# A change to a kernel

A Trainium2 kernel in raw Bass. Each change is traced through the code before it is run; then its result is given, and at the end why.

## The inputs

From the reference program:

~~~python
D_MODEL = 2048
BATCH = 1
SEQ = 256
DEPTH = 2
GRID_W = 64
CTX_LEN = 256
HD = 64
H_A = 8
D_A = H_A * HD
H_B = 12
HKV_B = 4
D_B = H_B * HD
KV_B = HKV_B * HD
H_C = 6
NOPE_C = 128
ROPE_DIM = 64
QK_C = NOPE_C + ROPE_DIM
V_C = 128
D_C = H_C * V_C
Q_LORA = 768
KV_LORA = 512
D_MIX = D_A + D_B + D_C
N_IN = 3 * D_A + D_B + 2 * KV_B + Q_LORA + KV_LORA + ROPE_DIM + D_MIX
NA_ROWS = 8
NA_COLS = 16
SW_WINDOW = 128
SW_BLOCK = 128
Q_BLOCK = 128
ROPE_BASE = 10000.0
ADA_SCALE = 0.5
EPS = 1e-6
NEG_INF = -1e30
DEPTH_2 = 1
MEM_LEN = 256
SG_CHUNK = 128
SG_GROUPS = 8
SG_WIDTH = D_MODEL // 2
SG_GROUP_DIM = SG_WIDTH // SG_GROUPS
GLA_HEADS = 4
GLA_DK = D_MODEL // 2
GLA_DV = D_MODEL
GLA_HEAD_K = GLA_DK // GLA_HEADS
GLA_HEAD_V = GLA_DV // GLA_HEADS
GLA_GATE_RANK = 16
GLA_TAU = 16.0
GLA_CHUNK = 64
GLA_LOG_DECAY_MIN = -1.0
XA_HEADS = 4
XA_HEAD_DIM = 128
XA_WIDTH = XA_HEADS * XA_HEAD_DIM
D_FF = 5632
CONV_WIDTH = 3
_drawn_inputs = setup_inputs
def setup_inputs(seed=0):
    out = dict(first_inputs(seed))
    for name, value in second_inputs(seed + 1).items():
        if name != "x":
            out[name + "_2"] = value
    return out
def setup_inputs(seed=0):
    import zlib
    import numpy as np
    out = dict(_drawn_inputs(seed))
    spreads = {}
    factors = {'norm_w': 8.0,
     'b_ada': 8.0,
     'qn_a': 8.0,
     'kn_a': 8.0,
     'rpb_a': 8.0,
     'qn_b': 8.0,
     'kn_b': 8.0,
     'sink_b': 8.0,
     'qa_norm': 8.0,
     'kva_norm': 8.0,
     'w_qb': 2.855,
     'qn_c': 8.0,
     'kn_c': 8.0,
     'sg_ln_b_2': 64.0,
     'ffn_conv_b_2': 31.608,
     'pre_norm_mix_2': 7.51,
     'sg_ln_g_2': 8.0,
     'sg_b_2': 8.0,
     'gla_w_gate2_2': 8.0,
     'gla_b_gate_2': 24.45,
     'gla_norm_g_2': 8.0,
     'post_norm_mix_2': 8.0,
     'pre_norm_xa_2': 8.0,
     'mem_norm_g_2': 8.0,
     'post_norm_xa_2': 8.0,
     'pre_norm_ffn_2': 8.0,
     'post_norm_ffn_2': 8.0}
    for name, (base, spread) in spreads.items():
        noise = np.random.default_rng([zlib.crc32(name.encode()), seed]).standard_normal(out[name].shape)
        drawn = base * np.exp(spread * noise) if base else spread * noise
        out[name] = __import__('jax').numpy.asarray(drawn.astype(out[name].dtype))
    for name, factor in factors.items():
        out[name] = (out[name] * factor).astype(out[name].dtype)
    return out
~~~

## The kernel

This version passes the check below. Parts that the changes do not touch are left out, as marked.

~~~python
from contextlib import ExitStack
import concourse.bass as bass
from concourse import mybir
F32 = mybir.dt.float32
F32R = mybir.dt.float32r
I32 = mybir.dt.int32
ACT = mybir.ActivationFunctionType
ALU = mybir.AluOpType
AX_X = mybir.AxisListType.X
P = 128
D = 2048
KT = D // P
# ... lines 13 to 15 left out
HD = 64
H_A, H_B, HKV_B, H_C = 8, 12, 4, 6
# ... lines 18 to 24 left out
SC64 = HD ** -0.5
# ... lines 26 to 36 left out
C_ID, C_FLIP, C_COS, C_SIN, C_MA, C_MB, C_TRI, C_BLK, C_SGM = (
# ... lines 38 to 56 left out
class Link:
# ... lines 58 to 63 left out
    def flat(self):
        self.n, self.k = self.n + self.k, 0
    def begin(self, i, start, per):
        self.off = i * per - start * per
    def end(self, iters, per):
        assert self.k == per, (self.k, per)
        self.n, self.k, self.off = self.n + iters * per, 0, 0
def run(eng, n, body, peel=0, link=None, per=0):
    def one(i):
        if link:
            link.flat()
        body(i)
        if link:
            link.flat()
    first, peel = (peel, peel) if peel >= 0 else (0, -peel)
    for i in range(min(first, n)):
        one(i)
    left = n - peel
    if left == 1:
        one(peel)
    elif left > 1:
        if link:
            link.flat()
        with eng.Fori(peel, n) as i:
            if link:
                link.begin(i, peel, per)
            body(i)
        if link:
            link.end(left, per)
def build(nc, A, out, xs):
    ds = bass.ds
    ctx = ExitStack()
    with ctx:
# ... lines 97 to 107 left out
        CN = place("consts", C_N)
        VT = place("vec_t", 116)
        BAT = place("b_ada_t", 96)
        HG = place("head_gain", 16)
        SCT = place("silu_c_t", 32).rearrange("p (s k) -> p k s", s=2)
        SC4 = place("silu_c_split", 64, F32R).rearrange("p (k x) -> p k x", k=KT)
        ADA = place("ada_t", LAYERS * 96).rearrange("p (l f s) -> p l f s", l=LAYERS, s=2)
        AMUL = place("norm_mul", 32).rearrange("p (s k) -> p s k", s=2)
# ... lines 116 to 122 left out
        RI = place("head_rinv", 4 * 35).rearrange("p (t n) -> p t n", t=4)
        SQC = place("c_sums", 8).rearrange("p (t n) -> p t n", t=4)
        RC = place("c_rinv", 8).rearrange("p (t n) -> p t n", t=4)
        NM = place("neg_max", 2)
        SUM = place("exp_sum", 2)
# ... lines 128 to 137 left out
        F = place("f_arena", 24832)
# ... lines 139 to 159 left out
        STQ = F[:, E0 + 6144:E0 + 6656].rearrange("p (t n) -> p t n", t=4)
        STK = F[:, E0 + 6656:E0 + 7168].rearrange("p (t n) -> p t n", t=4)
        QTA, KTA = F[:, E0 + 7168:E0 + 7680], F[:, E0 + 7680:E0 + 8192]
        STB = F[:, E0:E0 + 2048].rearrange("p (j t n) -> p j t n", j=4, t=4)
# ... lines 164 to 177 left out
        ident = CN[:, C_ID:C_ID + P]
        ones = F[:, E0 + 1024:E0 + 1024 + P]
        PS = ctx.enter_context(nc.psum_tensor("ps", [P, 8, NB], F32))
# ... lines 181 to 212 left out
        for l in range(LAYERS):
# ... lines 214 to 220 left out
            phase(f"c{l}", H_C, blk("P", A["w_qb"][l], 3, 2, 0, QK_C) + blk("P", A["w_kvb"][l], 2, 2, 0, 2 * NOPE))
# ... lines 222 to 259 left out
        SQ1 = [32 + sum(W1T[:b]) for b in range(9)]
        acc("win0", [4] * 8)
        acc("kpe0", [1])
        acc("c0", [4] * H_C)
# ... lines 264 to 267 left out
        acc("c1", [4] * H_C)
# ... lines 269 to 276 left out
        def acc_at(name, b, per=1, sub=0):
            if isinstance(b, int):
                return AC[name][b * per + sub]
            f1, d1, p1 = AC[name][per + sub]
            f2, d2, p2 = AC[name][2 * per + sub] if 2 * per + sub < len(AC[name]) else (None,) * 3
# ... lines 282 to 284 left out
        def need_free(st, ti):
            f, _, (pf, pt) = st
            if isinstance(pf, int) and pf + pt == 0:
# ... lines 288 to 316 left out
        UN, un = {}, [0]
        def units(name, n):
            UN[name] = un[0]
            un[0] += n
        for l in range(LAYERS):
# ... lines 322 to 324 left out
            units(f"c{l}", H_C * T)
# ... lines 326 to 333 left out
        stage_ready, qk_tr, qk_ready = sem("stage_ready"), sem("qk_tr"), sem("qk_ready")
        s_done, max_ready, exp_done = sem("s_done"), sem("max_ready"), sem("exp_done")
        t_done, pt_ready, o_done, o_evac = sem("t_done"), sem("pt_ready"), sem("o_done"), sem("o_evac")
# ... lines 337 to 389 left out
        CVT = F[:, 7168:7520].rearrange("p (w f) -> p w f", w=4)
# ... lines 391 to 395 left out
        def _(sp):
            for name in order:
                ph = PH[name]
                def body(i, ph=ph):
                    for j, (kind, kts, cols, src) in enumerate(ph.src):
# ... lines 401 to 411 left out
                        elif isinstance(i, int) and i == 0:
# ... lines 413 to 424 left out
                run(sp, ph.iters, body, peel=1)
# ... lines 426 to 503 left out
        def act_hi(act, ph, i, j):
# ... lines 505 to 507 left out
            if not (isinstance(s, int) and s < SPLIT_SLOTS):
# ... lines 509 to 550 left out
        def pe_ada(pe, ph, i, j, ci, n):
            pe.wait_ge(lo_ready, ph.s(i, j) + 1)
            if ci == 0 and not (isinstance(n, int) and n == 0):
# ... lines 554 to 569 left out
        def dve_ada_bias(dve, l, b, n):
            dve.wait_ge(ada_tr, n + 1)
            bias = BAT[:, ds(48 * l + 4 * b, 4)].unsqueeze(2).broadcast_to([P, 4, 2])
            nc.vector.tensor_tensor(ADA[:, l, ds(4 * b, 4), :], ADAP, bias, ALU.add).then_inc(ada_free, 1)
# ... lines 574 to 582 left out
        def pe_units(pe, nb, US, S, V, vdim, PB, PT):
            n = len(US)
            for k in range(n + 2):
# ... lines 586 to 589 left out
                if 1 <= k <= n:
                    u = k - 1
                    pe.wait_ge(exp_done, nb + u + 1)
                    if u:
                        pe.wait_ge(pt_ready, nb + u)
                    for q in range(len(US[u][1])):
                        tr = nc.tensor.transpose(PS[:, 6, q * P:q * P + P], PB[:, u % 2, q * P:q * P + P], ident)
                    tr.then_inc(t_done, 1)
                if k >= 2:
                    u = k - 2
                    pe.wait_ge(pt_ready, nb + u + 1)
                    if u:
                        pe.wait_ge(o_evac, nb + u)
                    kts = US[u][1]
                    for q, kt in enumerate(kts):
                        mm = nc.tensor.matmul(PS[:, 7, 0:vdim], PT[:, u % 2, q * P:q * P + P], V(u, kt),
                                              start=(q == 0), stop=(q == len(kts) - 1))
                    mm.then_inc(o_done, 1)
        def act_units(act, nb, US, PB, PT, sink=None):
            n = len(US)
            for k in range(n + 1):
                if k < n:
                    w = len(US[k][1]) * P
                    act.wait_ge(max_ready, nb + k + 1)
                    ins = nc.scalar.activation(PB[:, k % 2, 0:w], PS[:, 4 + k % 2, 0:w], ACT.Exp,
                                               bias=NM[:, k % 2:k % 2 + 1], accum_out=SUM[:, k % 2:k % 2 + 1])
                    if sink is not None:
                        ins = nc.scalar.activation(ES[:, k % 2:k % 2 + 1], sink(k), ACT.Exp, bias=NM[:, k % 2:k % 2 + 1])
                    ins.then_inc(exp_done, 1)
                if k >= 1:
                    u = k - 1
# ... lines 621 to 629 stand in the diff
                    b = bias(k) if bias else None
                    if b is not None:
                        sl, ap = b
                        L(nc.vector.tensor_tensor(PS[:, 4 + k % 2, sl], PS[:, 4 + k % 2, sl], ap, ALU.add))
                    mx = nc.vector.tensor_reduce(NM[:, k % 2:k % 2 + 1], PS[:, 4 + k % 2, 0:w], AX_X, ALU.max, negate=True)
                    if nsink is not None:
                        L(mx)
                        mx = nc.vector.tensor_tensor(NM[:, k % 2:k % 2 + 1], NM[:, k % 2:k % 2 + 1], nsink(k), ALU.min)
                    mx.then_inc(max_ready, 1)
                if 1 <= k <= n:
                    u = k - 1
                    q = u % 2
                    dve.wait_ge(exp_done, nb + u + 1)
                    if nsink is not None:
                        L(nc.vector.tensor_tensor(SUM[:, q:q + 1], SUM[:, q:q + 1], ES[:, q:q + 1], ALU.add))
                    L(nc.vector.reciprocal(RS[:, u % 4:u % 4 + 1], SUM[:, q:q + 1]))
                if k >= 2:
                    u = k - 2
                    dve.wait_ge(o_done, nb + u + 1)
                    nc.vector.tensor_scalar(dest(u), PS[:, 7, 0:vdim], RS[:, u % 4:u % 4 + 1], None,
                                            ALU.mult).then_inc(o_evac, 1)
        def attn_links(US, bias, sink):
            return sum((2 if sink else 0) + 1 + (1 if bias and bias(k) is not None else 0) for k in range(len(US)))
# ... lines 653 to 665 left out
        def _(pe):
# ... lines 667 to 672 left out
            def tr_tiles(src, T):
                return [lambda b, t=t: nc.tensor.transpose(PS[:, b, t * P:t * P + P], src(t), ident) for t in range(T)]
# ... lines 675 to 677 left out
            def vrow(v, k, o):
                return lambda b: nc.tensor.transpose(PS[:, b, o:o + k], VR[0:k, v, :], ident[0:k, 0:k])
# ... lines 680 to 682 left out
            for name, n, before in (("ada0", 2, 0), ("ada0b", 6, 2)):
                def ada_body(i):
                    for j in range(8):
                        pe_ada(pe, PH[name], i, j, j, before + i)
                        if j == 1 and not (isinstance(i, int) and i == 0):
                            pe_ada_turn(pe, before + i - 1)
                run(pe, n, ada_body, peel=1)
                pe_ada_turn(pe, before + n - 1)
            ada_n = [8]
            for l in range(LAYERS):
# ... lines 693 to 706 left out
                if l == 0:
                    def win_body(i):
                        st = acc_at("win0", i)
                        for c in range(8):
                            pe_block_part(pe, ph, i, S8, c, 2, NB, x1, range(4), st)
                            if c == 1 and not (isinstance(i, int) and i == 0):
                                pe_ada_turn(pe, ada_n[0] + i - 1)
                        for c in range(8):
                            pe_ada(pe, ph, i, 8 + c, c, ada_n[0] + i)
                    run(pe, 8, win_body, peel=1)
                    ada_n[0] += 8
                    pe_ada_turn(pe, ada_n[0] - 1)
                else:
                    for b in range(8):
                        pe_block(pe, ph, b, S8, 2, NB, x1, range(W1T[b]), AC["win1"][b])
                pe_narrow(pe, PH[f"kpe{l}"], ROPE, XT1, AC[f"kpe{l}"][0])
                if l == 0:
                    pe.wait_ge(ada_free, ada_n[0])
                f, _, _ = AC[f"kpe{l}"][0]
                pe.wait_ge(acc_free, f + 1)
                group(TRN[f"kpe{l}"][0], [lambda b, t=t: nc.tensor.transpose(
                    PS[:, b, t * ROPE:t * ROPE + ROPE], KPT[:, t * P:t * P + P], ident[0:ROPE, 0:ROPE]) for t in range(4)])
                pe.wait_ge(tr_free, TRN[f"kpe{l}"][0] + 1)
                US = a_units(T)
# ... lines 731 to 740 stand in the diff
                        hh, t = US[k][0]
                        r = slice(64 * hh, 64 * hh + 64)
                        kr = krange(t)
                        yield nc.tensor.matmul(PS[:, 4 + k % 2, 0:kr.stop - kr.start], QTA[r, t * P:t * P + P],
                                               KTA[r, kr], start=True, stop=True)
                    pe_units(pe, UN[f"a{l}"] + i * len(US), US, S,
                             lambda u, kt: U[:, kt, ds(VA + i * 128 + 64 * US[u][0][0], 64)], HD, PBUF, PTB)
                run(pe, 4, a_body)
                UB = b_units(T)
                def b_body(i):
                    pe.wait_ge(stage_ready, 6 * l + 4 + i + 1)
                    for j in range(4):
                        for t in range(T if j < 3 else 4):
                            tr = nc.tensor.transpose(PS[:, 4 + j, t * P:t * P + P], STB[:, j, t, :], ident)
                        tr.then_inc(qk_tr, 1)
                    pe.wait_ge(qk_ready, 40 * l + 8 + 4 * i + 4)
                    def S(k):
                        j, hh, t = UB[k][0]
                        r = slice(64 * hh, 64 * hh + 64)
                        kr = krange(t)
                        yield nc.tensor.matmul(PS[:, 4 + k % 2, 0:kr.stop - kr.start], QKB[r, j, t * P:t * P + P],
                                               QKB[r, 3, kr], start=True, stop=True)
                    pe_units(pe, UN[f"b{l}"] + i * len(UB), UB, S,
                             lambda u, kt: U[:, kt, ds(VB + i * 128 + 64 * UB[u][0][1], 64)], HD, PBUF, PTB)
                run(pe, 2, b_body)
                pe.wait_ge(o_evac, UN[f"b{l}"] + 2 * len(UB))
                pe.wait_ge(lat_ready, l + 1)
                for k in range(10):
                    col = CQ + k * P
                    group(TRN[f"cq{l}"][0] + k, tr_tiles(lambda t: U[:, t, col:col + P], T if k < 6 else 4))
# ... lines 771 to 777 stand in the diff
                        kts, cols = ph.src[j][1], ph.src[j][2]
                        X, o, kn = (CQT, 0, 6) if j < 2 else (CKVT, QK_C, 4)
                        mm = None
                        for t in range(4):
                            if j == 0:
                                pe.wait_ge(acc_free, need_free(st, t))
                            if j < 2 and t >= T:
                                continue
                            for kk in range(kts):
                                k = (j % 2) * kts + kk
                                mm = nc.tensor.matmul(PS[:, t, o:o + cols], X[:, k, t * P:t * P + P],
                                                      RAW[:, ph.raw_slot(j), kk * cols:(kk + 1) * cols],
                                                      start=(k == 0), stop=(k == kn - 1))
# ... lines 791 to 796 stand in the diff
                        for t in range(T if j < 2 else 4):
                            src = (CS[:, t, lo:lo + n] if j < 2 else CS[:, t, QK_C:QK_C + NOPE] if j == 2
                                   else KRC[:, t, :])
                            tr = nc.tensor.transpose(PS[0:n, 4 + j, t * P:t * P + P], src, ident)
                        tr.then_inc(qk_tr, 1)
                    pe.wait_ge(qk_ready, 40 * l + 16 + 4 * i + 4)
                    def S(k):
                        t = UC[k][0][0]
                        kr = krange(t)
                        o = PS[:, 4 + k % 2, 0:kr.stop - kr.start]
                        yield nc.tensor.matmul(o, QKC[:, 0, t * P:t * P + P], QKC[:, 2, kr], start=True, stop=False)
                        yield nc.tensor.matmul(o, QKC[0:ROPE, 1, t * P:t * P + P], QKC[0:ROPE, 3, kr],
# ... lines 809 to 815 stand in the diff
                    if l == 0:
                        for c in range(8):
                            pe_block_part(pe, ph, b, S8, c, 2, NB, x1, range(T), AC["z0"][b])
                            if c == 1 and b:
                                pe_ada_turn(pe, ada_n[0] + b - 1)
                        for c in range(8):
                            pe_ada(pe, ph, b, 8 + c, c, ada_n[0] + b)
                    else:
                        pe_block(pe, ph, b, S8, 2, NB, x1, range(T), AC["z1"][b])
                if l == 0:
                    ada_n[0] += 4
                    pe_ada_turn(pe, ada_n[0] - 1)
                    pe.wait_ge(ada_free, ada_n[0])
                pe.wait_ge(z_used, 16 * l + 4 * T)
                for k in range(KT):
                    group(TRN[f"y{l}"][0] + k, tr_tiles(lambda t: U[:, t, ocol(k):ocol(k) + P], T))
                ng = 8 if l == 0 else 4
                for k in range(ng):
# ... lines 834 to 839 left out
                if l == 0:
                    def wout_body(i):
                        st = acc_at("wout0", i)
                        for c in range(8):
                            pe_block_part(pe, ph, i, S8, c, 2, NB, x1, range(4), st)
                            if c == 1 and not (isinstance(i, int) and i == 0):
# ... lines 846 to 848 left out
                    run(pe, 4, wout_body, peel=1)
                    ada_n[0] += 4
                    pe_ada_turn(pe, ada_n[0] - 1)
                else:
                    run(pe, 4, lambda i: pe_block(pe, PH["wout1"], i, S8, 2, NB, x1, range(2), acc_at("wout1", i)))
# ... lines 854 to 857 left out
            run(pe, 4, lambda i: pe_block(pe, PH["uv"], i, S8, 2, NB, hT, range(2), acc_at("uv", i)))
            pe.wait_ge(sg_in, 64)
            pe.wait_ge(tr_free, TRN["sgw"][0])
            for k in range(2):
                group(TRN["sgw"][0] + k, [lambda b, g=g: nc.tensor.transpose(
                    PS[:, b, (g % 4) * P:(g % 4) * P + P], SGWR[:, g, :], ident) for g in range(4 * k, 4 * k + 4)])
# ... lines 864 to 876 left out
            run(pe, 4, ma_body)
            pe_narrow(pe, PH["glr"], GR, [HT[:, 0], HT[:, 1]], AC["glr"][0])
            def qkvo_body(i):
                pe_block(pe, PH["qkvo"], i, S8, 2, NB, hT, range(2), acc_at("qkvo", i))
                if isinstance(i, int) and i == 0:
# ... lines 882 to 887 left out
            run(pe, 12, qkvo_body, peel=1)
            pe.wait_ge(tr_free, TRN["gl"][0] + 4)
            pe.wait_ge(gl_a, 1)
            def gla_body(i):
# ... lines 892 to 898 left out
                for t in range(2):
                    for d in range(2):
                        tr = nc.tensor.transpose(PS[:, 6, (2 * t + d) * P:(2 * t + d + 1) * P],
                                                 BCS[:, t, GK + d * P:GK + d * P + P], ident)
                tr.then_inc(gl_dec, 1)
                pe.wait_ge(gl_qk, 3 * i + 2)
                for X, b in ((QIN, 7), (KIN, 0)):
                    for d in range(2):
                        for t in range(2):
                            tr = nc.tensor.transpose(PS[:, b, (2 * d + t) * P:(2 * d + t + 1) * P],
                                                     X[:, t, d * P:d * P + P], ident)
                    tr.then_inc(gl_tr, 1)
# ... lines 911 to 940 left out
            run(pe, GH, gla_body)
# ... lines 942 to 948 left out
            run(pe, 4, mb_body)
# ... lines 950 to 956 left out
            run(pe, 4, lambda i: pe_block(pe, PH["wo2"], i, S8, 2, NB, hT, range(2), acc_at("wo2", i)))
# ... lines 958 to 966 left out
            for h in range(XH):
                group(TRN["qkx"][0] + h, [lambda b, q=q, h=h: nc.tensor.transpose(
                    PS[:, b, q * P:q * P + P], (QX if q < 2 else KX)[:, q % 2, h * XD:h * XD + XD], ident)
# ... lines 970 to 975 left out
            pe_units(pe, UN["x"], XU, SX, lambda u, kt: VX[:, kt, XU[u][0][0] * XD:XU[u][0][0] * XD + XD], XD, PBX, PTX)
            pe.wait_ge(o_evac, UN["x"] + len(XU))
# ... lines 978 to 983 left out
            run(pe, 2, xo_body)
# ... lines 985 to 989 left out
            group(TRN["conv"][0], [lambda b, w=w: nc.tensor.transpose(
                PS[:, b, 2 * FT * w:2 * FT * w + 2 * FT], VRC[0:2 * FT, w, :], ident[0:2 * FT, 0:2 * FT])
# ... lines 992 to 995 left out
            def up_body(i):
                for b in range(2):
                    for c in range(8):
                        j = 8 * b + c
                        pe.wait_ge(lo_ready, ph.s(i, j) + 1)
                        for f in (2 * (c // 4), 2 * (c // 4) + 1):
                            if c % 4 == 0 and not (isinstance(i, int) and i == 0):
# ... lines 1003 to 1013 left out
            run(pe, 11, up_body, peel=1)
# ... lines 1015 to 1020 left out
            run(pe, 2, dn_body)
        @block.scalar
        def _(act):
# ... lines 1024 to 1027 left out
            def to_split(name, n, tmp, w, scale=None, bias=None):
                n0, s0 = TRN[name]
                for k in range(n):
# ... lines 1031 to 1035 left out
                    if scale is None:
                        nc.scalar.copy(dst, src).then_inc(tr_free, 1)
                    else:
                        nc.scalar.activation(dst, src, ACT.Copy, scale=scale(k)).then_inc(tr_free, 1)
# ... lines 1040 to 1045 left out
            def sums(name, src, T, junk, scale_dst=None):
# ... lines 1047 to 1050 left out
                if scale_dst is not None:
                    act.wait_ge(rinv_ready, m + 1)
                    for t in range(T):
                        ins = nc.scalar.activation(scale_dst[:, t], src[:, t], ACT.Copy, scale=RINV[:, t:t + 1])
# ... lines 1055 to 1058 left out
            def hi_loop(ph, js, evac, peel=1, last=True):
                def body(i):
                    for q, j in enumerate(js):
# ... lines 1062 to 1065 left out
                        elif q == 0 and evac and not (isinstance(i, int) and i == 0):
                            evac(i - 1)
                run(act, ph.iters, body, peel=peel)
                if evac and last and len(js) <= 8:
                    evac(ph.iters - 1)
            def evac_to(name, ph, j, T, dst, fn=ACT.Copy):
# ... lines 1072 to 1081 left out
            nc.scalar.mul(HG[:, 0:2], PS[:, 4, 384:386], SC64)
            nc.scalar.copy(HG[:, 2:4], PS[:, 4, 386:388])
            nc.scalar.mul(HG[:, 4:6], PS[:, 4, 388:390], SC192)
            nc.scalar.copy(HG[:, 6:16], PS[:, 4, 390:400])
# ... lines 1086 to 1088 left out
            for l in range(LAYERS):
# ... lines 1090 to 1100 left out
                for t in range(2):
                    ins = nc.scalar.activation(X4[:, t], X4[:, t], ACT.Copy, scale=RINV[:, t:t + 1])
# ... lines 1103 to 1107 left out
                for k in range(KT):
# ... lines 1109 to 1112 left out
                    for st in range(2):
                        ins = nc.scalar.activation(TMP[:, s % 2, 256 * st:256 * st + 256],
                                                   PS[:, 4 + (n0 + k) % 4, 256 * st:256 * st + 256], ACT.Identity,
                                                   scale=AMUL[:, st, k:k + 1], bias=ADA[:, l, k, st:st + 1])
# ... lines 1117 to 1125 left out
                if l == 0:
                    def win_body(i):
                        for q in S16:
                            act_hi(act, ph, i, q)
                            if q > 8 and q % 2:
                                t = (q - 9) // 2
                                u_evac(i, t, 4, None if isinstance(i, int) and i == 0 else 4 * i + t - 3)
                    run(act, 8, win_body, peel=1)
# ... lines 1134 to 1143 left out
                act.wait_ge(ada_free, 16)
                gemm_wait(act, AC[f"kpe{l}"][0], 0, 1, ph, 0, 0)
                nc.scalar.copy(KPT, PS[0:ROPE, 0, :]).then_inc(acc_free, 1)
                def kpe(b):
                    v = b[:, 0:4 * ROPE].rearrange("p (t n) -> p t n", t=4)
                    nc.scalar.activation(SQK, v, ACT.Square).then_inc(ss_ready, 1)
                    return nc.scalar.copy(U[:, :, KPE:KPE + ROPE], v)
                copies(TRN[f"kpe{l}"][0], kpe)
                root(f"u{l}", RI[:, :, 0:34], RI[:, :, 0:34])
                act.wait_ge(rinv_ready, NI[f"u{l}"] + 1)
                for t in range(4):
                    if t < T:
                        nc.scalar.activation(U[:, t, CQ:CQ + Q_LORA], U[:, t, CQ:CQ + Q_LORA], ACT.Copy,
                                             scale=RI[:, t, 32:33])
                    ins = nc.scalar.activation(U[:, t, CKV:CKV + KV_LORA], U[:, t, CKV:CKV + KV_LORA], ACT.Copy,
                                               scale=RI[:, t, 33:34])
                ins.then_inc(lat_ready, 1)
                US = a_units(T)
# ... lines 1162 to 1170 stand in the diff
                def b_body(i):
                    for j in range(4):
                        act.wait_ge(qk_tr, 40 * l + 8 + 4 * i + j + 1)
                        w = P * (T if j < 3 else 4)
                        nc.scalar.copy(QKB[:, j, 0:w], PS[:, 4 + j, 0:w]).then_inc(qk_ready, 1)
                    def sink(k):
                        j, hh, _ = UB[k][0]
                        return GB[:, l, ds(256 + 6 * i + 3 * hh + j, 1)]
                    act_units(act, UN[f"b{l}"] + i * len(UB), UB, PBUF, PTB, sink)
                run(act, 2, b_body)
                for k in range(10):
                    w = P * (T if k < 6 else 4)
                    dst = CQT[:, k, 0:w] if k < 6 else CKVT[:, k - 6, 0:w]
                    v = 96 + 6 * l + k if k < 6 else 108 + 4 * l + k - 6
                    copies(TRN[f"cq{l}"][0] + k, lambda b: nc.scalar.activation(
                        dst, b[:, 0:w], ACT.Copy, scale=VT[:, v:v + 1]))
                ph = PH[f"c{l}"]
# ... lines 1188 to 1193 stand in the diff
                        else:
                            act.wait_ge(plain_used, ph.p(i, 3) + 1)
                        o = 0 if t < T else QK_C
                        nc.scalar.copy(CS[:, t, o:448], PS[:, t, o:448]).then_inc(acc_free, 1)
                    act.wait_ge(acc_free, st[0] + 4)
                    squares([(JUNKC, CS[:, t, 0:QK_C], SQC[:, t, 0:1]) for t in range(T)]
                            + [(JUNKC[:, 0:NOPE], CS[:, t, QK_C:QK_C + NOPE], SQC[:, t, 1:2]) for t in range(4)], c_raw)
                    act.wait_ge(c_ms, 6 * l + i + 1)
                    nc.scalar.activation(RC, SQC, ACT.Sqrt).then_inc(c_rt, 1)
                    for j in range(4):
                        act.wait_ge(qk_tr, 40 * l + 16 + 4 * i + j + 1)
                        w, n = P * (T if j < 2 else 4), (NOPE if j % 2 == 0 else ROPE)
                        if j % 2 == 0:
                            ins = nc.scalar.activation(QKC[:, j, 0:w], PS[:, 4 + j, 0:w], ACT.Copy,
                                                       scale=HG[:, 4 + j + l:5 + j + l])
                        else:
                            ins = nc.scalar.copy(QKC[0:n, j, 0:w], PS[0:n, 4 + j, 0:w])
                        ins.then_inc(qk_ready, 1)
                    act_units(act, UN[f"c{l}"] + i * len(UC), UC, PBC, PTC)
                run(act, H_C, c_body, link=L, per=T + 3)
# ... lines 1214 to 1243 left out
            def sig_loop(name, js):
# ... lines 1245 to 1254 left out
                run(act, 4, body, peel=0)
# ... lines 1256 to 1269 left out
            def log_exp():
                L(nc.scalar.activation(LA, LA, ACT.Exp, scale=-1.0))
            def log_ln():
                nc.scalar.activation(LA, LA, ACT.Ln, bias=1.0).then_inc(gl_l, 1)
# ... lines 1274 to 1290 left out
            def gla_body(i):
# ... lines 1292 to 1298 left out
                nc.scalar.activation(E2, BCS[:, :, 0:GK], ACT.Exp, scale=-1.0).then_inc(gl_exp, 1)
# ... lines 1300 to 1313 left out
            run(act, GH, gla_body)
# ... lines 1315 to 1336 left out
            for j in range(8):
# ... lines 1338 to 1345 left out
                if j == 6:
                    act.wait_ge(rinv_ready, NI["hx"] + 1)
                    for t in range(2):
                        ins = nc.scalar.activation(MRG[:, t], X2[:, t], ACT.Copy, scale=RINV[:, t:t + 1])
# ... lines 1350 to 1360 left out
            act_units(act, UN["x"], XU, PBX, PTX)
# ... lines 1362 to 1383 left out
            def aff(i, b, f):
# ... lines 1385 to 1390 left out
                nc.scalar.activation(CV[:, b, f, :], PS[:, 4 * b + f, 0:256], ACT.Identity, scale=CVT[:, 2, ds(c, 1)],
                                     bias=CVT[:, 3, ds(c, 1)]).then_inc(up_aff, 1)
# ... lines 1393 to 1401 left out
            def up_body(i):
                for b in range(2):
                    for c in range(8):
                        act_hi(act, ph, i, 8 * b + c)
                        pi, pb = (i, 0) if b else (i - 1, 1)
                        if isinstance(pi, int) and pi < 0:
# ... lines 1408 to 1410 left out
            run(act, 11, up_body, peel=1)
# ... lines 1412 to 1430 left out
        def _(dve):
# ... lines 1432 to 1454 left out
            def lo_loop(ph, js, evac=None, links=0, later=None, own=None):
                def body(i):
                    for q, j in enumerate(js):
# ... lines 1458 to 1460 left out
                        for fn, at in ((evac, 0), (later, 3)):
                            if fn and q == at and not (isinstance(i, int) and i == 0):
                                fn(i - 1)
                run(dve, ph.iters, body, peel=1, link=L, per=links)
# ... lines 1465 to 1495 left out
            for l in range(LAYERS):
# ... lines 1497 to 1533 left out
                def u_sums(i, t, n):
                    dve.wait_ge(sq_ready, n + 1)
                    V.tensor_reduce(SSA[:, t, ds(8 * i, 8)], SQ4[:, t, :].rearrange("p (h n) -> p h n", n=HD),
                                    AX_X, ALU.add).then_inc(sq_used, 1)
                if l == 0:
                    ph = PH["win0"]
                    def win_body(i):
                        for q in S16:
                            dve_lo(dve, ph, i, q)
                            if not (isinstance(i, int) and i == 0):
# ... lines 1544 to 1550 left out
                    run(dve, 8, win_body, peel=1)
# ... lines 1552 to 1565 left out
                V.tensor_reduce(SSL[:, :, 0:1], SSA[:, :, CQ // HD:CKV // HD], AX_X, ALU.add)
                L(V.tensor_reduce(SSL[:, :, 1:2], SSA[:, :, CKV // HD:KPE // HD], AX_X, ALU.add))
                V.tensor_scalar(RI[:, :, 0:16], SSA[:, :, 0:16], 1.0 / HD, EPS, ALU.mult, ALU.add)
                V.tensor_scalar(RI[:, :, 16:32], SSA[:, :, QB // HD:VB // HD], 1.0 / HD, EPS, ALU.mult, ALU.add)
# ... lines 1570 to 1572 left out
                V.tensor_reduce(SSL[:, :, 2:3], SQK, AX_X, ALU.add).then_inc(ms_ready, 1)
                dve.wait_ge(rt_ready, m + 1)
                V.reciprocal(RI[:, :, 0:34], RI[:, :, 0:34]).then_inc(rinv_ready, 1)
                dve.wait_ge(rinv_ready, m + 1)
                for t in range(4):
                    q = U[:, t, QB:QB + 12 * HD].rearrange("p (h n) -> p h n", n=HD)
                    k = U[:, t, KB:KB + 4 * HD].rearrange("p (h n) -> p h n", n=HD)
                    for x, n, tab in ((q, 12, 0), (k, 4, 1)):
                        if t < 2:
                            L(rope(x, RT[:, tab, 0, t], RT[:, tab, 1, t],
                                   SQT[:, 0, 0:n * HD].rearrange("p (h n) -> p h n", n=HD),
                                   SQT[:, 1, 0:n * HD].rearrange("p (h n) -> p h n", n=HD), n))
                        elif t < T or tab == 1:
                            L(TT(x, x, bc(g[tab], n), ALU.mult))
                kl = U[:, 0:2, KPE:KPE + ROPE]
                L(rope2(kl, RT[:, 3], SQT[:, 0, 0:128].rearrange("p (t n) -> p t n", t=2),
                        SQT[:, 0, 128:256].rearrange("p (t n) -> p t n", t=2)))
                kc = U[:, 2:4, KPE:KPE + ROPE]
# ... lines 1591 to 1603 stand in the diff
                            "p h k -> p (h k)"))
# ... lines 1605 to 1612 stand in the diff
                        for hh in range(2):
                            h = 6 * i + 3 * hh + j
                            TT(STB[:, j, 0:T, hh * HD:hh * HD + HD], U[:, 0:T, ds(QB + h * HD, HD)],
                               RI[:, 0:T, ds(16 + h, 1)].broadcast_to([P, T, HD]), ALU.mult)
                    TT(STB[:, 3, :, :].rearrange("p t (h n) -> p t h n", n=HD),
                       U[:, :, ds(KB + i * 128, 128)].rearrange("p t (h n) -> p t h n", n=HD),
                       RI[:, :, ds(28 + 2 * i, 2)].unsqueeze(3).broadcast_to([P, 4, 2, HD]),
                       ALU.mult).then_inc(stage_ready, 1)
                    def bias(k):
                        j, hh, t = UB[k][0]
                        return None if t >= 2 else (slice(128, 256) if t == 0 else slice(0, 128),
                                                    CN[:, C_MB + t * P:C_MB + t * P + P])
                    def dest(u):
                        j, hh, t = UB[u][0]
                        return U[:, t, ds(QB + (6 * i + 3 * hh + j) * HD, HD)]
                    def nsink(k):
                        j, hh, t = UB[k][0]
                        return NSINK[:, ds(6 * i + 3 * hh + j, 1)]
                    dve_units(dve, L, UN[f"b{l}"] + i * len(UB), UB, bias, dest, HD, nsink)
                run(dve, 2, b_body, link=L, per=3 * len(UB) + sum(1 for u in UB if u[0][2] < 2))
                UC = c_units(T)
                def c_body(i):
                    b = 6 * l + i
                    dve.wait_ge(c_raw, b + 1)
                    L(TT(SQC[:, :, 1:2], SQC[:, :, 1:2], SSL[:, :, 2:3], ALU.add))
                    V.tensor_scalar(SQC, SQC, 1.0 / QK_C, EPS, ALU.mult, ALU.add).then_inc(c_ms, 1)
                    dve.wait_ge(c_rt, b + 1)
                    L(V.reciprocal(RC, RC))
                    q = CS[:, 0:T, 0:QK_C]
                    TT(q, q, RC[:, 0:T, 0:1].broadcast_to([P, T, QK_C]), ALU.mult)
                    k = CS[:, :, QK_C:QK_C + NOPE]
                    TT(k, k, RC[:, :, 1:2].broadcast_to([P, 4, NOPE]), ALU.mult)
                    L(TT(KRC, U[:, :, KPE:KPE + ROPE], RC[:, :, 1:2].broadcast_to([P, 4, ROPE]), ALU.mult))
                    if T > 2:
                        qc = CS[:, 2:4, NOPE:QK_C]
                        TT(qc, qc, bc(g[2], 2), ALU.mult)
                    rope2(CS[:, 0:2, NOPE:QK_C], RT[:, 2], RTC[:, 0], RTC[:, 1]).then_inc(c_stage, 1)
                    dve_units(dve, L, UN[f"c{l}"] + i * len(UC), UC, None,
                              lambda u: U[:, UC[u][0][0], ds(CQ + i * NOPE, NOPE)], NOPE)
                run(dve, H_C, c_body, link=L, per=4 + len(UC))
                dve.wait_ge(o_evac, UN[f"c{l}"] + H_C * len(UC))
# ... lines 1654 to 1691 left out
                for k in range(8 if l == 0 else 4):
# ... lines 1693 to 1696 left out
                    TT(DIAG[:, k % 2, :].rearrange("p (f n) -> p f n", f=4), bc(ident, 4), gate,
# ... lines 1698 to 1743 left out
            for k in range(4):
                n, t, gh = TRN["sg"][0] + k, k // 2, k % 2
                dve.wait_ge(tr_done, n + 1)
                for gq in range(4):
                    gg = 4 * gh + gq
                    u = ZU[:, t, gg * P:gg * P + P]
                    ins = V.scalar_tensor_tensor(u, PS[:, 4 + n % 4, gq * P:gq * P + P], HG[:, 8 + gg:9 + gg], u,
# ... lines 1751 to 1781 left out
            run(dve, 12, lambda i: [dve_lo(dve, PH["qkvo"], i, j) for j in range(8)], peel=-3)
# ... lines 1783 to 1808 left out
            run(dve, GH, gla_body)
# ... lines 1810 to 1863 left out
            dve_units(dve, L, UN["x"], XU, None, lambda u: OX[:, XU[u][0][1], XU[u][0][0] * XD:XU[u][0][0] * XD + XD], XD)
            split("ox", 4, TMP2, 256, lambda x, k: YT[:, x, k, :])
            run(dve, 2, lambda i: [dve_lo(dve, PH["xo"], i, j) for j in range(4)])
# ... lines 1867 to 1890 left out
            def up_body(i):
                for b in range(2):
                    for c in range(8):
                        dve_lo(dve, ph, i, 8 * b + c)
                        pi, pb = (i, 0) if b else (i - 1, 1)
                        if isinstance(pi, int) and pi < 0:
# ... lines 1897 to 1899 left out
            run(dve, 11, up_body, peel=1, link=L, per=8)
# ... lines 1901 to 1903 left out
            run(dve, 2, lambda i: [dve_lo(dve, PH["down"], i, j) for j in range(44)])
# ... lines 1905 to 1954 left out
~~~

## The check

Each version is built for the chip and then run in the instruction-level simulator with its race detector on. The run must end, and the outputs must be finite and agree with the reference within bounds. A version can fail by a data race, a semaphore race, a deadlock, NaN or inf, wrong values, a read of memory that it has not written, or a refusal by the build. The simulator fills memory that was never written with NaN and refuses most reads of bytes that still belong to an earlier tile. The race detector takes semaphore waits and drains, with what follows from them, as order. Queue order serves between TensorE's matmuls and transposes, except in the row-tile case below; on another engine it does not order a compute instruction's write after an earlier compute instruction's read, whatever the distance. It also counts as data races, when nothing orders them, two engines on one PSUM bank and 32-partition quadrant, reads included; two matmuls from different row tiles of one tiling mode into one bank and quadrant; and two Pool instructions in which different Q7 cores both read or both write the same 16 partitions, the cores being counted from each operand's start partition. A wait on an engine's compute instruction covers its earlier compute instructions. Most reads of SBUF or PSUM bytes last written under another tensor's name are refused, padding included.

## Change 1, to the kernel above

~~~diff
--- before.py
+++ after.py
@@ -621,9 +621,11 @@
                     w = len(US[u][1]) * P
                     act.wait_ge(t_done, nb + u + 1)
                     nc.scalar.copy(PT[:, u % 2, 0:w], PS[:, 6, 0:w]).then_inc(pt_ready, 1)
-        def dve_units(dve, L, nb, US, bias, dest, vdim, nsink=None):
+        def dve_units(dve, L, nb, US, bias, dest, vdim, nsink=None, ahead=None):
             n = len(US)
             for k in range(n + 2):
+                if k == 3 and ahead:
+                    ahead()
                 if k < n:
                     w = len(US[k][1]) * P
                     dve.wait_ge(s_done, nb + k + 1)
@@ -731,10 +733,10 @@
                 def a_body(i):
                     pe.wait_ge(stage_ready, 6 * l + i + 1)
                     for t in range(T):
-                        tr = nc.tensor.transpose(PS[:, 6, t * P:t * P + P], STQ[:, t, :], ident)
+                        tr = nc.tensor.transpose(PS[:, 2, t * P:t * P + P], STQ[:, t, :], ident)
                     tr.then_inc(qk_tr, 1)
                     for t in range(4):
-                        tr = nc.tensor.transpose(PS[:, 7, t * P:t * P + P], STK[:, t, :], ident)
+                        tr = nc.tensor.transpose(PS[:, 3, t * P:t * P + P], STK[:, t, :], ident)
                     tr.then_inc(qk_tr, 1)
                     pe.wait_ge(qk_ready, 40 * l + 2 * i + 2)
                     def S(k):
@@ -771,7 +773,7 @@
                 pe.wait_ge(tr_free, TRN[f"cq{l}"][0] + 10)
                 ph = PH[f"c{l}"]
                 UC = c_units(T)
-                def c_body(i):
+                def c_gemm(i):
                     st = acc_at(f"c{l}", i)
                     for j in range(4):
                         pe.wait_ge(raw_full[ph.raw_slot(j)], ph.raw_full(i, j))
@@ -791,6 +793,9 @@
                             if j == 3 and t < 3:
                                 mm.then_inc(acc_done, 1)
                         mm.then_inc(plain_used, 1)
+                def c_body(i):
+                    if not (isinstance(i, int) and i == H_C - 1):
+                        c_gemm(i + 1)
                     pe.wait_ge(c_stage, 6 * l + i + 1)
                     for j in range(4):
                         n, lo = (NOPE, 0) if j % 2 == 0 else (ROPE, NOPE)
@@ -809,7 +814,9 @@
                                                start=False, stop=True)
                     pe_units(pe, UN[f"c{l}"] + i * len(UC), UC, S,
                              lambda u, kt: CS[:, kt, QK_C + NOPE:QK_C + 2 * NOPE], NOPE, PBC, PTC)
-                run(pe, H_C, c_body)
+                c_gemm(0)
+                run(pe, H_C - 1, c_body)
+                c_body(H_C - 1)
                 pe.wait_ge(o_evac, UN[f"c{l}"] + H_C * len(UC))
                 ph = PH[f"z{l}"]
                 for b in range(4):
@@ -1162,9 +1169,9 @@
                 def a_body(i):
                     b = 40 * l + 2 * i
                     act.wait_ge(qk_tr, b + 1)
-                    nc.scalar.activation(QTA[:, 0:T * P], PS[:, 6, 0:T * P], ACT.Copy, scale=HG[:, l:l + 1]).then_inc(qk_ready, 1)
+                    nc.scalar.activation(QTA[:, 0:T * P], PS[:, 2, 0:T * P], ACT.Copy, scale=HG[:, l:l + 1]).then_inc(qk_ready, 1)
                     act.wait_ge(qk_tr, b + 2)
-                    nc.scalar.activation(KTA, PS[:, 7, :], ACT.Copy, scale=HG[:, 2 + l:3 + l]).then_inc(qk_ready, 1)
+                    nc.scalar.activation(KTA, PS[:, 3, :], ACT.Copy, scale=HG[:, 2 + l:3 + l]).then_inc(qk_ready, 1)
                     act_units(act, UN[f"a{l}"] + i * len(US), US, PBUF, PTB)
                 run(act, 4, a_body)
                 UB = b_units(T)
@@ -1188,6 +1195,7 @@
                 UC = c_units(T)
                 def c_body(i):
                     st = acc_at(f"c{l}", i)
+                    act.wait_ge(o_done, UN[f"c{l}"] + i * len(UC))
                     for t in range(4):
                         if t < 3:
                             act.wait_ge(acc_done, st[1] + t + 1)
@@ -1591,13 +1599,14 @@
                 L(TT(kc, kc, bc(g[3], 2), ALU.mult))
                 US = a_units(T)
                 bias_a = [None]
-                def a_body(i):
+                def a_stage(i):
                     for o, n, dst in ((QA, T, STQ), (KA, 4, STK)):
                         h0 = (o // HD) + 2 * i
                         ins = TT(dst[:, 0:n].rearrange("p t (h n) -> p t h n", n=HD),
                                  U[:, 0:n, ds(o + i * 128, 128)].rearrange("p t (h n) -> p t h n", n=HD),
                                  RI[:, 0:n, ds(h0, 2)].unsqueeze(3).broadcast_to([P, n, 2, HD]), ALU.mult)
                     ins.then_inc(stage_ready, 1)
+                def a_body(i):
                     def bias(k):
                         hh, t = US[k][0]
                         return None if t >= 2 else (slice(0, 256), BIASA[:, t, ds(2 * i + hh, 1), :].rearrange(
@@ -1605,8 +1614,13 @@
                     def dest(u):
                         hh, t = US[u][0]
                         return U[:, t, ds(QA + i * 128 + 64 * hh, HD)]
-                    dve_units(dve, L, UN[f"a{l}"] + i * len(US), US, bias, dest, HD)
-                run(dve, 4, a_body, link=L, per=len(US) + sum(1 for u in US if u[0][1] < 2))
+                    dve_units(dve, L, UN[f"a{l}"] + i * len(US), US, bias, dest, HD, None,
+                              None if isinstance(i, int) and i == 3 else lambda: a_stage(i + 1))
+                a_stage(0)
+                run(dve, 3, a_body, link=L, per=len(US) + sum(1 for u in US if u[0][1] < 2))
+                L.flat()
+                a_body(3)
+                L.flat()
                 UB = b_units(T)
                 def b_body(i):
                     for j in range(3):
~~~

### Trace

1. The hunks, in order.
- H1: `dve_units` gains `ahead`, called at `k == 3`.
- H2: PE `a_body` transposes `STQ`, `STK` into PSUM banks 2, 3 instead of 6, 7.
- H3: the PE GEMM part of `c_body` becomes `c_gemm(i)`; banks 0 to 3, `acc_free`, `acc_done`, `raw_full`, `plain_used`.
- H4: the new PE `c_body(i)` calls `c_gemm(i + 1)` before `pe.wait_ge(c_stage, 6 * l + i + 1)`, except for `i == 5`.
- H5: `c_gemm(0)`, a loop of 5 trips, then `c_body(5)`.
- H6: ACT `a_body` reads banks 2, 3 into `QTA`, `KTA`.
- H7: ACT `c_body` first waits `o_done >= UN[f"c{l}"] + i * len(UC)`.
- H8: DVE staging of `STQ`, `STK` becomes `a_stage(i)`.
- H9: `a_stage(0)` first, `a_stage(i + 1)` as `ahead`, 3 loop trips, then `a_body(3)`.

2. H3 to H5 and H7, deadlock? Layer 0 has T = 4 (`qk_tr` counts 8 + 8 + 24 = 40 per layer). `c_gemm(1)` waits `acc_free` through `need_free`, which ACT trip 0 gives by copying `PS[:, t, o:448]`. That needs only `acc_done` and `plain_used` of `c_gemm(0)` and `o_done >= UN["c0"]`, already reached by the B units. ACT then squares, DVE increments `c_stage`, and PE, done with `c_gemm(1)`, proceeds. In trip i, `c_gemm(i + 1)` needs ACT trip i's copies, which need `o_done` of trip i−1's units; PE issued those earlier. The last trip has no GEMM. No cycle appears. `acc_at(f"c{l}", i + 1)` receives a loop expression running 1 to 5, inside the six entries.

3. H7, is `CS` protected? ACT trip i+1 overwrites `CS[:, t, o:448]`. PE's last reads are the PV matmuls on `CS[:, kt, QK_C + NOPE:QK_C + 2 * NOPE]`, the last of which carries `o_done` = `UN + (i + 1) * len(UC)`. The new wait asks for exactly that value, and it covers the earlier transposes of `CS`. DVE's in-place writes of `CS` precede `c_stage`, which PE waited on before those transposes. The write after read is closed by the added line.

4. Banks 0 to 3 in C. `c_gemm(i + 1)` writes bank t only after `acc_free` for that tile; ACT reads it after `acc_done` or `plain_used`. Units use banks 4 to 7, so running the GEMM early meets no second engine there.

5. Banks 4 to 7 in C, bank 7 above all. PE trip i+1 writes `PS[0:n, 4 + j, ...]`; j = 3 is bank 7. DVE's last evacuation of trip i reads `PS[:, 7, 0:vdim]` and increments `o_evac`. PE waits `c_stage >= 6 * l + i + 2`, incremented by DVE's `rope2` in trip i+1, issued after that evacuation, and a wait covers the engine's earlier instructions. Banks 4 to 6 were read by ACT before its copies, which lead through `c_raw` to `c_stage`. All four banks are ordered.

6. H8, H9, `STQ`/`STK` overwrite. At k = 3 of trip i, DVE has passed `s_done >= nb + 3`, set by a PE matmul issued after the transposes of `STQ`, `STK` for trip i. The rewrite is therefore ordered after PE's reads. `a_stage(i + 1)` reads `U` columns `QA + (i + 1) * 128`, while `dest` writes `QA + i * 128 + 64 * hh`; these are disjoint. `stage_ready` still rises four times per layer in A, and `a_stage` adds no `L` link, so `per` holds.

7. H2, H6, banks 2 and 3. At trip 0 the last user of banks 0 to 3 in view is the `kpe` accumulation in bank 0; ACT's earlier evacuations precede its `acc_free` increment, which PE waits on with `pe.wait_ge(acc_free, f + 1)`. In trip i+1 the transposes follow PE's wait `qk_ready >= 40 * l + 2 * i + 2`, which covers ACT's reads of banks 2, 3. ACT's rewrite of `QTA`, `KTA` waits on `qk_tr`, from transposes issued after all score matmuls of trip i. Each access has its wait.

8. What did the late `stage_ready` guard before? In the passing code DVE staged trip i+1 after its final `tensor_scalar(dest(u), PS[:, 7, 0:vdim], ...)` of trip i, so `pe.wait_ge(stage_ready, ...)` covered that read of bank 7. Now the increment comes at k = 3, before it. With n = `len(US)` units (8 for T = 4, two `hh` by four t), take trips 0 and 1, nb = `UN["a0"]`. DVE's read for u = 7 waits `o_done >= nb + 8` and increments `o_evac` to nb + 8. PE's next write to bank 7 is the PV matmul of trip 1, u = 0, at k = 2. `if u: pe.wait_ge(o_evac, nb + u)` is skipped for u = 0. Is the read ordered otherwise?

9. Follow the chain. That matmul waits `pt_ready >= nb' + 1`, with nb' = nb + 8. This comes from ACT's copy of bank 6, issued after `act.wait_ge(max_ready, nb' + 1)` at k = 0 of trip 1. `max_ready` at that value is incremented by DVE's `tensor_reduce` at k = 0 of trip 1, issued after the evacuation of u = 7 in trip 0. A wait covers the engine's earlier instructions, so evacuation → `max_ready` → ACT → `pt_ready` → matmul. The suspicion closes; the same chain holds into `a_body(3)`.

10. Banks 4, 5, 6 across A trips. Score S(0) of trip 1 writes bank 4, last read by ACT's Exp of unit 6; PE waited `exp_done >= nb + 7` in trip 0. S(1) writes bank 5, covered by `exp_done >= nb + 8`. The bank 6 transpose at u = 0 skips its `pt_ready` wait, but PE waited `pt_ready >= nb + 8` at k = 9 of trip 0. `PT[:, 0]` is rewritten by ACT after `t_done`, which follows the PV matmuls of trip 0. The lines that issue S (586 to 589) are left out.

11. `NM` and `SUM` across trips. ACT's Exp at k = 0 of trip 1 writes `SUM[:, 0]`, last read by DVE's reciprocal for u = 6, earlier than the reduce behind `max_ready`. DVE's write of `NM[:, 0]` follows its `exp_done` waits of trip 0. `RS` slots are rewritten after an `exp_done` that descends from the same reduce. No gap is found.

12. A to B boundary. `a_body(3)` has no `ahead`, and B's `stage_ready` still follows the last A evacuation, so B's transposes into banks 4 to 7 stay ordered. In layer 1, T = 2 gives n = 4 and k runs to 5, so k = 3 is reached and `s_done >= nb + 3` has been waited.

13. Semaphore races. `stage_ready` for trip i+1 is incremented after `s_done`, which follows PE's wait for value i+1. The new `o_done` wait is on a counter incremented by TensorE alone; the Trainium skill, page "PSUM — Partial Sum Buffer", states that matmuls complete in program order. ACT's trip i+1 wait is met by one increment, and later increments depend on ACT's own progress.

14. Weighing. No deadlock, race or count mismatch follows from the printed lines. The riskiest accesses are the first PV matmul into bank 7 of each later A trip, closed through `act.wait_ge(max_ready, nb + k + 1)`, and the `CS` overwrite, closed by `act.wait_ge(o_done, UN[f"c{l}"] + i * len(UC))`. The forecast is a pass.

Verdict before the run: it passes the check (chance of passing: 82 in 100).

### Result

The version passed the check.

## Why change 1 passed

A near version failed with a data race:

~~~text
PsumBankConflict: PSUM bank conflict (core 0): DVE READ(ps) and the earlier PE WRITE(ps) both use PSUM bank 7, partitions 0-31, and nothing orders them: the earlier instruction is PE instruction #2312 and engine DVE is only synchronized with PE instructions through #2304.
Prior Instruction I-3145 :  PE Matmult out=[dt.float32@ps_set+3968:[[4096, 128], [1, 128]]] in=[dt.float32@consts_52_set:[[1218, 128], [1, 128]], dt.float32@f_arena_79_set+23680:[[24832, 128], [1, 128]]] start_tensor_calc=True stop_tensor_calc=True is_transpose=True tile_size=(128, 128) tile_position=(0, 0)  update:S[qk_tr]++1
[cut]
~~~

From that version to this one:

~~~diff
--- before.py
+++ after.py
@@ -734,8 +734,8 @@
                     pe.wait_ge(stage_ready, 6 * l + i + 1)
                     for t in range(T):
-                        tr = nc.tensor.transpose(PS[:, 6, t * P:t * P + P], STQ[:, t, :], ident)
+                        tr = nc.tensor.transpose(PS[:, 2, t * P:t * P + P], STQ[:, t, :], ident)
                     tr.then_inc(qk_tr, 1)
                     for t in range(4):
-                        tr = nc.tensor.transpose(PS[:, 7, t * P:t * P + P], STK[:, t, :], ident)
+                        tr = nc.tensor.transpose(PS[:, 3, t * P:t * P + P], STK[:, t, :], ident)
                     tr.then_inc(qk_tr, 1)
                     pe.wait_ge(qk_ready, 40 * l + 2 * i + 2)
@@ -1170,7 +1170,7 @@
                     b = 40 * l + 2 * i
                     act.wait_ge(qk_tr, b + 1)
-                    nc.scalar.activation(QTA[:, 0:T * P], PS[:, 6, 0:T * P], ACT.Copy, scale=HG[:, l:l + 1]).then_inc(qk_ready, 1)
+                    nc.scalar.activation(QTA[:, 0:T * P], PS[:, 2, 0:T * P], ACT.Copy, scale=HG[:, l:l + 1]).then_inc(qk_ready, 1)
                     act.wait_ge(qk_tr, b + 2)
-                    nc.scalar.activation(KTA, PS[:, 7, :], ACT.Copy, scale=HG[:, 2 + l:3 + l]).then_inc(qk_ready, 1)
+                    nc.scalar.activation(KTA, PS[:, 3, :], ACT.Copy, scale=HG[:, 2 + l:3 + l]).then_inc(qk_ready, 1)
                     act_units(act, UN[f"a{l}"] + i * len(US), US, PBUF, PTB)
                 run(act, 4, a_body)
@@ -1196,4 +1196,5 @@
                 def c_body(i):
                     st = acc_at(f"c{l}", i)
+                    act.wait_ge(o_done, UN[f"c{l}"] + i * len(UC))
                     for t in range(4):
                         if t < 3:
~~~

The weakest place is PSUM bank 7 at the boundary between A trips. `a_stage(i + 1)` now increments `stage_ready` at `k == 3`, before DVE's last `tensor_scalar(dest(u), PS[:, 7, 0:vdim], ...)` of trip i. In the original kernel the staging came after that read, so `pe.wait_ge(stage_ready, ...)` covered it.

The near version kept the `STK` transposes in bank 7. Their only wait was the early `stage_ready`, so they were unordered against that last read. The message shows a PE transpose with `update:S[qk_tr]++1` writing 128 columns at `ps_set+3968`. That equals 7 × 512 + 3 × 128, which is bank 7, t = 3. The message names the reader only as a DVE read of bank 7. In the printed A code that read is the evacuation `tensor_scalar`, and `pe.wait_ge(o_evac, nb + u)` covers every evacuation of a trip except the last. The gap from #2304 to #2312 is eight PE instructions, which matches the four `STQ` and four `STK` transposes after the last PV matmul. The added `o_done` wait belongs to part C, and the message does not concern it.

The rule comes from the message and the Trainium skill, page "PSUM — Partial Sum Buffer": two engines on one bank and quadrant need a semaphore order; if they access it at the same time, the chip raises a collision error, mostly with wrong data.

This version holds because of `nc.tensor.transpose(PS[:, 3, t * P:t * P + P], STK[:, t, :], ident)`, with ACT reading `PS[:, 3, :]`. The next bank 7 write is then the first PV matmul. It waits on `pt_ready`, which follows ACT's `max_ready` wait on a DVE reduce issued after the evacuation. This version on a chip: not run.

The trace in hindsight. Steps 8 and 9 decided the forecast: step 8 saw that the early `stage_ready` no longer covers DVE's last read of bank 7, and step 9 closed the next matmul through `max_ready` and `pt_ready`. Step 7 checked banks 2 and 3 for safety but did not say that the move off bank 7 removes the conflict, which the near run shows. Steps 2 and 4 rested on the left-out bodies of `need_free` and `acc_at`. Steps 6 and 10 rested on the left-out lines issuing S. T = 4, n = 8 and n = 4 were inferred, since the definitions of `T` and `a_units` are not printed. The `qk_tr` count of 40 that step 2 cites does not depend on `T` and gives no support for T = 4. The pass settles these for the simulator only.

To carry over. When a producer's ready increment is moved earlier in its engine's queue, list every read it used to follow, then check each write behind the consumer's wait against those reads by PSUM bank.
